# A change to a kernel

A Trainium2 kernel in Tile. Each change is traced through the code before it is run; then its result is given, and at the end why.

## The inputs

From the reference program:

~~~python
D_MODEL = 2048
BATCH = 1
SEQ = 256
DEPTH = 1
S5_WIDTH = D_MODEL // 2
S5_GROUP = 16
S5_GROUPS = S5_WIDTH // S5_GROUP
S5_STATE = 64
DT_MIN = 1e-3
DT_MAX = 1e-1
S5_MAX_RE = -1e-4
HGRN_WIDTH = D_MODEL // 2
HGRN_EXPAND = 128
HGRN_HEADS = HGRN_WIDTH // HGRN_EXPAND
HGRN_HEAD_DIM = HGRN_EXPAND
HGRN_CHUNK = 64
D_FF = 5632
CONV_WIDTH = 3
RMS_EPS = 1e-6
N_IN = S5_WIDTH + 4 * HGRN_WIDTH + 2 * D_MODEL
kernel_name = 'hybrid_s5_hgrn2_gated_merge_block'
_first_inputs = setup_inputs
_narrow_inputs = setup_inputs
~~~

The reference program's inputs, by name, type and shape:

~~~text
x: float32 [1, 256, 2048]
ln_mix_g: float32 [1, 2048]
w_in: float32 [1, 2048, 9216]
s5_a_re: float32 [1, 64, 64]
s5_a_im: float32 [1, 64, 64]
s5_log_dt: float32 [1, 64]
s5_b_re: float32 [1, 64, 64, 16]
s5_b_im: float32 [1, 64, 64, 16]
s5_c_re: float32 [1, 64, 16, 64]
s5_c_im: float32 [1, 64, 16, 64]
s5_d: float32 [1, 64, 16]
s5_w_glu: float32 [1, 1024, 1024]
s5_b_glu: float32 [1, 1024]
w_proj_s5: float32 [1, 1024, 2048]
hgrn_lb_logits: float32 [2, 1024]
hgrn_norm_g: float32 [1, 1024]
w_proj_hgrn: float32 [1, 1024, 2048]
w_out: float32 [1, 2048, 2048]
ln_ffn_g: float32 [1, 2048]
w_up: float32 [1, 2048, 11264]
conv_w: float32 [1, 3, 11264]
conv_b: float32 [1, 11264]
w_down: float32 [1, 5632, 2048]
ln_final_g: float32 [2048]
~~~

## The kernel

This version passes the check below. Parts that the changes do not touch are left out, as marked.

~~~python
import math
from contextlib import ExitStack
import numpy as np
import concourse.bass as bass
import concourse.tile as tile
from concourse import mybir
from concourse._compat import with_exitstack
F32 = mybir.dt.float32
F32R = mybir.dt.float32r
I32 = mybir.dt.int32
U8 = mybir.dt.uint8
AF = mybir.ActivationFunctionType
ALU = mybir.AluOpType
P = 128
D = 2048
T = 256
NKC = D // P
WID = 1024
NF = 5632
EPS = 1e-6
S5_MAX_RE = -1e-4
TWO_PI = float(np.nextafter(np.float32(2 * math.pi), np.float32(0)))
HALF_PI = float(np.float32(math.pi / 2))
ROUND = 12582912.0
ROUND12 = 3072.0
C_ID, C_IOTA, C_IOTA16, C_GG, C_CM = 0, 128, 144, 160, 162
C_N = 166
LEVELS = (1, 2, 4, 8, 16, 32, 64)
# ... lines 29 to 44 left out
def _inv_two_pi():
    parts, rest = [], 1.0 / (2.0 * math.pi)
    for _ in range(3):
        e = math.floor(math.log2(rest))
        q = 2.0 ** (e - 11)
        v = math.floor(rest / q) * q
        parts.append(v)
        rest -= v
    return parts
# ... lines 54 to 61 left out
):
    nc = tc.nc
    V, A, G, S, PE = nc.vector, nc.scalar, nc.gpsimd, nc.sync, nc.tensor
    LA = 2
    LOAD_AHEAD = 6
    CREDIT = 1.4
    cst = ctx.enter_context(tc.tile_pool(name="cst", bufs=1))
    wp = ctx.enter_context(tc.tile_pool(name="wp", bufs=1))
    up = ctx.enter_context(tc.tile_pool(name="up", bufs=1))
    tp = ctx.enter_context(tc.tile_pool(name="tp", bufs=1))
    psm = ctx.enter_context(tc.tile_pool(name="psm", bufs=2, space=bass.MemoryType.PSUM))
    psb = ctx.enter_context(tc.tile_pool(name="psb", bufs=1, space=bass.MemoryType.PSUM))
    psx = ctx.enter_context(tc.tile_pool(name="psx", bufs=2, space=bass.MemoryType.PSUM))
    dram = ctx.enter_context(tc.tile_pool(name="dram", bufs=1, space=bass.MemoryType.DRAM))
    N_UNITS = 26
    uid = [0]
    def unit(dt=F32):
        uid[0] += 1
        return up.tile([P, 1024], dt, tag="u4", name=f"u{uid[0]}", bufs=N_UNITS)
    def tmp(dt=F32):
        uid[0] += 1
        return tp.tile([P, 512], dt, tag="tmp", name=f"t{uid[0]}", bufs=6)
    def reload_tile():
        uid[0] += 1
        return tp.tile([P, 512], F32, tag="rl", name=f"rl{uid[0]}", bufs=2)
    def scratch():
        uid[0] += 1
        return dram.tile([P, 512], F32, name=f"d{uid[0]}")
    def axbank():
        uid[0] += 1
        return psx.tile([P, 512], F32, tag="ax", name=f"ax{uid[0]}")
    def v3(t, n):
        return t.rearrange("p (a b) -> p a b", a=n)
    class Chunks:
        def __init__(self, n, dt=F32):
            self.units = [unit(dt) for _ in range(n // 4)]
        def at(self, k, n=1):
            return self.units[k // 4][:, (k % 4) * T:(k % 4 + n) * T]
    cf = cst.tile([P, C_N], F32, name="cf")
    S.dma_start(out=cf, in_=cst_f)
    ident = cf[:, C_ID:C_ID + P]
    x_tok = [[unit() for _ in range(2)] for _ in range(2)]
# ... lines 104 to 111 left out
    packA, packB = pack[0:104, 0:P], pack[0:64, P:2 * P]
    packC = [pack[0:P if i < 2 else 96, (2 + i) * P:(3 + i) * P] for i in range(3)]
    def rows(ap):
        return ap.rearrange("o (r c) -> (o r) c", c=P)
    A.dma_start(out=packA[0:16, :], in_=rows(ln_mix_g))
    A.dma_start(out=packA[16:32, :], in_=rows(lb_logits))
    G.dma_start(out=packA[32:40, :], in_=s5_d.rearrange("o (r g) c -> (o r) (g c)", g=8))
    G.dma_start(out=packA[40:48, :], in_=rows(b_glu))
    G.dma_start(out=packA[48:56, :], in_=rows(norm_g))
    A.dma_start(out=packA[56:72, :], in_=rows(ln_ffn_g))
    A.dma_start(out=packA[72:104, :], in_=a_re.rearrange("o (q g) p -> (o q) (g p)", g=2))
    A.dma_start(out=packB[0:32, :], in_=a_im.rearrange("o (q g) p -> (o q) (g p)", g=2))
    ldt = pack[0:64, 5 * P:5 * P + 2]
    G.dma_start(out=ldt[32:64, :], in_=log_dt.rearrange("o (q g) -> (o q) g", g=2))
    cw_rows = conv_w.rearrange("o j (r c) -> (o j r) c", c=P)
    G.dma_start(out=packC[0], in_=cw_rows[0:128, :])
    G.dma_start(out=packC[1], in_=cw_rows[128:256, :])
    G.dma_start(out=packC[2][0:8, :], in_=cw_rows[256:264, :])
    G.dma_start(out=packC[2][8:96, :], in_=rows(conv_b))
    masks = cst.tile([P, len(LEVELS), P], U8, name="masks")
    mraw = unit()
    G.dma_start(out=v3(mraw[:, 0:len(LEVELS) * P], len(LEVELS)), in_=cst_m)
    G.tensor_copy(masks, v3(mraw[:, 0:len(LEVELS) * P], len(LEVELS)))
    ones = cst.tile([P, P], F32, name="ones")
    G.memset(ones, 1.0)
    epsc = cst.tile([P, 1], F32, name="epsc")
    G.memset(epsc, EPS)
    halfpi = cst.tile([P, 1], F32, name="halfpi")
    G.memset(halfpi, HALF_PI)
    colA = cst.tile([P, 104], F32, name="colA")
    colB = cst.tile([P, 64], F32, name="colB")
    colC = cst.tile([P, 352], F32, name="colC")
    g_mix = colA[:, 0:16]
    d_col = colA[:, 32:40]
    bglu_col = colA[:, 40:48]
    ng_col = colA[:, 48:56]
    g_ffn = colA[:, 56:72]
    lb_col = cst.tile([P, 8], F32, name="lb_col")
    oml_col = cst.tile([P, 8], F32, name="oml_col")
    def conv_col(j, n):
        return colC[:, j * 88 + n:j * 88 + n + 1]
# ... lines 153 to 155 left out
    jobs = [0]
    def weight_step(src, mm, need=None, extra_load=None):
        st = Step()
        st.src, st.mm, st.need, st.extra_load = src, mm, need, extra_load
        st.after = None
        steps.append(st)
        return st
    def load_step(st):
        uid[0] += 1
        st.w = wp.tile([P, 1024], F32, tag="wr", name=f"wr{uid[0]}", bufs=4)
        S.dma_start(out=v3(st.w, st.src.shape[1]), in_=st.src)
    def split_step(st):
        uid[0] += 1
        st.wh = wp.tile([P, 1024], F32R, tag="wh", name=f"wh{uid[0]}", bufs=LA + 1)
        st.wl = wp.tile([P, 1024], F32R, tag="wl", name=f"wl{uid[0]}", bufs=LA + 1)
        A.copy(st.wh, st.w)
        V.tensor_tensor(out=st.wl, in0=st.w, in1=st.wh.bitcast(F32), op=ALU.subtract)
    def split_pair(hi, lo, src):
        A.copy(hi, src)
        V.tensor_tensor(out=lo, in0=src, in1=hi.bitcast(F32), op=ALU.subtract)
    def new_job():
        jobs[0] += 1
        return jobs[0]
    def mm_bank():
        uid[0] += 1
        return psm.tile([P, 2, 512], F32, tag="mm", name=f"mm{uid[0]}")
    def fm_job(wap, c0, nkc, xs, epi, need=None, extra_load=None):
        job = new_job()
        box = {}
        ng = nkc // 4
        for g in range(ng):
            def mm(st, g=g):
                if g == 0:
                    box["ps"] = mm_bank()
                ps = box["ps"]
                wh, wl = v3(st.wh, 4), v3(st.wl, 4)
                for j in range(2):
                    for k in range(4):
                        kc = 4 * g + k
                        xh, xl = xs(kc)
                        cols = slice(j * P, (j + 1) * P)
                        first, last = kc == 0, kc == nkc - 1
                        PE.matmul(ps[:, j, :T], wh[:, k, cols], xh, start=first, stop=False)
                        PE.matmul(ps[:, j, :T], wh[:, k, cols], xl, start=False, stop=False)
                        PE.matmul(ps[:, j, :T], wl[:, k, cols], xh, start=False, stop=last)
            src = wap[0, g * 512:(g + 1) * 512, c0:c0 + 256].rearrange("(k p) c -> p k c", p=P)
            st = weight_step(src, mm, need(g) if need else None, extra_load if g == 0 else None)
        st.after = (job, lambda: epi(box["ps"]))
        return job
    def tm_job(wap, c0, width, nkc, kper, xs, epi, need=None, extra_load=None):
        job = new_job()
        box = {}
        ng = nkc // kper
        for g in range(ng):
            def mm(st, g=g):
                if g == 0:
                    box["ps"] = mm_bank()
                ps = box["ps"]
                wh, wl = v3(st.wh, kper), v3(st.wl, kper)
                for k in range(kper):
                    kc = kper * g + k
                    xh, xl = xs(kc)
                    first, last = kc == 0, kc == nkc - 1
                    for j in range(2):
                        tok = slice(j * P, (j + 1) * P)
                        o = ps[:, j, :width]
                        PE.matmul(o, xh[:, tok], wh[:, k, :], start=first, stop=False)
                        PE.matmul(o, xl[:, tok], wh[:, k, :], start=False, stop=False)
                        PE.matmul(o, xh[:, tok], wl[:, k, :], start=False, stop=last)
            src = wap[0, g * kper * P:(g + 1) * kper * P, c0:c0 + width].rearrange("(k p) c -> p k c", p=P)
            st = weight_step(src, mm, need(g) if need else None, extra_load if g == 0 else None)
        st.after = (job, lambda: epi(box["ps"]))
        return job
    def rstd_of(dst, ssum, n, scale):
        v = cst.tile([P, n], F32, tag=f"rs_v{n}", name=f"rsv{uid[0]}")
        s = cst.tile([P, n], F32, tag=f"rs_s{n}", name=f"rss{uid[0]}")
        uid[0] += 1
        A.activation(out=s, in_=ssum, func=AF.Sqrt, bias=epsc, scale=scale)
        V.tensor_scalar(out=v, in0=ssum, scalar1=scale, scalar2=EPS, op0=ALU.mult, op1=ALU.add)
        V.reciprocal(out=dst, in_=s)
        V.tensor_tensor(out=s, in0=dst, in1=dst, op=ALU.mult)
        V.tensor_tensor(out=s, in0=s, in1=v, op=ALU.mult)
        V.tensor_scalar(out=s, in0=s, scalar1=-0.5, scalar2=1.5, op0=ALU.mult, op1=ALU.add)
        V.tensor_tensor(out=dst, in0=dst, in1=s, op=ALU.mult)
    def broadcast_rows(dst, r):
        ax = axbank()
        for j in range(2):
            dg = tp.tile([P, P], F32, tag="dg", name=f"dg{uid[0]}", bufs=2)
            uid[0] += 1
            V.tensor_scalar(out=dg, in0=ident, scalar1=r[:, j:j + 1], scalar2=None, op0=ALU.mult)
            PE.matmul(ax[:, j * P:(j + 1) * P], ones, dg, start=True, stop=True)
        V.tensor_copy(dst, ax[:, :T])
    hT_h = wp.tile([P, NKC, T], F32R, tag="actH", name="hT_h")
    hT_l = wp.tile([P, NKC, T], F32R, tag="actL", name="hT_l")
    R_bc = cst.tile([P, T], F32, name="R_bc")
    xT_dram = [scratch() for _ in range(8)]
    def x_phase():
        ss = cst.tile([P, 2, 4], F32, name="ss_x")
        for c in range(2):
            for j in range(2):
                for h in range(2):
                    junk = tmp()
                    A.activation(out=junk, in_=x_tok[j][c][:, h * 512:(h + 1) * 512], func=AF.Square,
                                 accum_out=ss[:, j, 2 * c + h:2 * c + h + 1])
        ssum = cst.tile([P, 2], F32, name="ssum_x")
        V.tensor_reduce(out=ssum, in_=ss, axis=mybir.AxisListType.X, op=ALU.add)
        r = cst.tile([P, 2], F32, name="r_x")
        rstd_of(r, ssum, 2, 1.0 / D)
        broadcast_rows(R_bc, r)
        ax = axbank()
        PE.transpose(ax[:, 0:104], packA, ident[:104, :104])
        V.tensor_copy(colA, ax[:, 0:104])
        for kp in range(8):
            ax = axbank()
            for a in range(2):
                kc = 2 * kp + a
                for j in range(2):
                    PE.transpose(ax[:, a * T + j * P:a * T + (j + 1) * P],
                                 x_tok[j][kc // 8][:, (kc % 8) * P:(kc % 8 + 1) * P], ident)
            xt = tmp()
            A.copy(xt, ax)
            A.dma_start(out=xT_dram[kp], in_=xt)
            h32 = tmp()
            for a in range(2):
                kc = 2 * kp + a
                V.scalar_tensor_tensor(out=h32[:, a * T:(a + 1) * T], in0=ax[:, a * T:(a + 1) * T],
                                       scalar=g_mix[:, kc:kc + 1], in1=R_bc, op0=ALU.mult, op1=ALU.mult)
            split_pair(hT_h[:, 2 * kp:2 * kp + 2, :], hT_l[:, 2 * kp:2 * kp + 2, :], v3(h32, 2))
    def xs_h(kc):
        return hT_h[:, kc, :], hT_l[:, kc, :]
    u_t = Chunks(8)
    act = {}
    def ensure(name, n=8):
        if name not in act:
            act[name] = Chunks(n)
        return act[name]
    def epi_u(p):
        def epi(ps):
            A.copy(v3(u_t.at(2 * p, 2), 2), ps[:, :, :T])
        return epi
    def epi_q(p):
        def epi(ps):
            A.activation(out=v3(ensure("q").at(2 * p, 2), 2), in_=ps[:, :, :T], func=AF.Silu)
        return epi
    def epi_f(p):
        def epi(ps):
            f, k = ensure("f"), ensure("k")
            t1, t2 = tmp(), tmp()
            A.activation(out=v3(t1, 2), in_=ps[:, :, :T], func=AF.Sigmoid)
            A.activation(out=v3(t2, 2), in_=ps[:, :, :T], func=AF.Sigmoid, scale=-1.0)
            for a in range(2):
                n = 2 * p + a
                A.activation(out=f.at(n), in_=t1[:, a * T:(a + 1) * T], func=AF.Identity,
                             scale=oml_col[:, n:n + 1], bias=lb_col[:, n:n + 1])
                A.activation(out=k.at(n), in_=t2[:, a * T:(a + 1) * T], func=AF.Copy, scale=oml_col[:, n:n + 1])
        return epi
    def epi_spill(dst, func):
        def epi(ps):
            t = tmp()
            A.activation(out=v3(t, 2), in_=ps[:, :, :T], func=func)
            A.dma_start(out=dst, in_=t)
        return epi
    def epi_v(p):
        def epi(ps):
            if "v" not in act:
                act["v"] = [unit(), unit()]
            for j in range(2):
                A.copy(act["v"][j][:, p * 256:(p + 1) * 256], ps[:, j, :256])
        return epi
    g_dram = [scratch() for _ in range(4)]
    gs_dram = [scratch() for _ in range(8)]
    gh_dram = [scratch() for _ in range(8)]
    for p in range(4):
        fm_job(w_in, 0 + 256 * p, 16, xs_h, epi_u(p))
    for p in range(4):
        fm_job(w_in, 1024 + 256 * p, 16, xs_h, epi_q(p))
    for p in range(4):
        fm_job(w_in, 4096 + 256 * p, 16, xs_h, epi_spill(g_dram[p], AF.Silu))
    for p in range(4):
        fm_job(w_in, 2048 + 256 * p, 16, xs_h, epi_f(p))
    for p in range(8):
        fm_job(w_in, 5120 + 256 * p, 16, xs_h, epi_spill(gs_dram[p], AF.Sigmoid))
    for p in range(4):
        tm_job(w_in, 3072 + 256 * p, 256, 16, 4, xs_h, epi_v(p))
    for p in range(8):
        fm_job(w_in, 7168 + 256 * p, 16, xs_h, epi_spill(gh_dram[p], AF.Sigmoid))
    def sp_tiles():
        store = unit()
        n = [0]
        def new(dt=F32):
            i = n[0]
            n[0] += 1
            assert i < 32
            t = store[:, i * 32:(i + 1) * 32]
            return t if dt == F32 else t.bitcast(dt)
        return new
    def exp_parts(new, xin):
        w = xin.shape[1]
        def nw(dt=F32):
            return new(dt)[:, 0:w]
        xc, n, t, r, e, si = nw(), nw(), nw(), nw(), nw(), nw(I32)
        V.tensor_scalar(out=xc, in0=xin, scalar1=-88.0, scalar2=88.3, op0=ALU.max, op1=ALU.min)
        V.tensor_scalar(out=n, in0=xc, scalar1=1.4426950408889634, scalar2=ROUND, op0=ALU.mult, op1=ALU.add)
        V.tensor_scalar(out=n, in0=n, scalar1=-ROUND, scalar2=None, op0=ALU.add)
        V.scalar_tensor_tensor(out=r, in0=n, scalar=-0.693359375, in1=xc, op0=ALU.mult, op1=ALU.add)
        V.scalar_tensor_tensor(out=r, in0=n, scalar=2.12194440e-4, in1=r, op0=ALU.mult, op1=ALU.add)
        V.tensor_scalar(out=t, in0=r, scalar1=1.9875691500e-4, scalar2=1.3981999507e-3, op0=ALU.mult, op1=ALU.add)
# ... lines 363 to 365 left out
        V.tensor_tensor(out=t, in0=t, in1=r, op=ALU.mult)
        V.tensor_tensor(out=t, in0=t, in1=r, op=ALU.mult)
        V.tensor_tensor(out=e, in0=t, in1=r, op=ALU.add)
        V.tensor_scalar(out=si, in0=n, scalar1=127.0, scalar2=8388608.0, op0=ALU.add, op1=ALU.mult)
        return e, si.bitcast(F32)
    def side_s5():
        V.tensor_copy(packB[32:64, :].rearrange("q (g p) -> q g p", g=2),
                      ldt[32:64, :].unsqueeze(2).to_broadcast([32, 2, 64]))
        ax = axbank()
        PE.transpose(ax[:, 0:64], packB, ident[:64, :64])
        V.tensor_copy(colB, ax[:, 0:64])
        ax = axbank()
# ... lines 378 to 385 left out
        V.tensor_tensor(out=m, in0=l0, in1=l1, op=ALU.max)
        z = new()[:, 0:16]
        V.tensor_tensor(out=z[:, 0:8], in0=l0, in1=m, op=ALU.subtract)
        V.tensor_tensor(out=z[:, 8:16], in0=l1, in1=m, op=ALU.subtract)
        e, s = exp_parts(new, z)
        V.scalar_tensor_tensor(out=z, in0=e, scalar=1.0, in1=s, op0=ALU.add, op1=ALU.mult)
        V.tensor_tensor(out=e0, in0=z[:, 0:8], in1=z[:, 8:16], op=ALU.add)
        V.reciprocal(out=e1, in_=e0)
        V.tensor_tensor(out=lb_col, in0=z[:, 0:8], in1=e1, op=ALU.mult)
        V.tensor_scalar(out=oml_col, in0=lb_col, scalar1=-1.0, scalar2=1.0, op0=ALU.mult, op1=ALU.add)
# ... lines 396 to 399 left out
        V.tensor_scalar(out=lam_re, in0=colA[:, 72:104], scalar1=S5_MAX_RE, scalar2=None, op0=ALU.min)
        e, s = exp_parts(new, colB[:, 32:64])
        V.scalar_tensor_tensor(out=dt_, in0=e, scalar=1.0, in1=s, op0=ALU.add, op1=ALU.mult)
        V.tensor_tensor(out=la, in0=lam_re, in1=dt_, op=ALU.mult)
        V.tensor_tensor(out=th, in0=lam_im, in1=dt_, op=ALU.mult)
        yield 2.5
        e, s = exp_parts(new, la)
        mag_c = cst.tile([P, 32], F32, name="mag")
        V.scalar_tensor_tensor(out=mag_c, in0=e, scalar=1.0, in1=s, op0=ALU.add, op1=ALU.mult)
        V.tensor_tensor(out=em1, in0=e, in1=s, op=ALU.mult)
        V.scalar_tensor_tensor(out=em1, in0=s, scalar=-1.0, in1=em1, op0=ALU.add, op1=ALU.add)
# ... lines 411 to 413 left out
        t1, thh, thl, hi, lo, ph, pr = (new2() for _ in range(7))
        V.tensor_scalar(out=t1, in0=th, scalar1=4097.0, scalar2=None, op0=ALU.mult)
        V.tensor_tensor(out=thh, in0=t1, in1=th, op=ALU.subtract)
        V.tensor_tensor(out=thh, in0=t1, in1=thh, op=ALU.subtract)
        V.tensor_tensor(out=thl, in0=th, in1=thh, op=ALU.subtract)
        for i, (src, c) in enumerate(((thh, c1), (thh, c2), (thl, c1))):
# ... lines 420 to 430 left out
        V.scalar_tensor_tensor(out=lo, in0=thl, scalar=c2, in1=lo, op0=ALU.mult, op1=ALU.add)
        V.scalar_tensor_tensor(out=lo, in0=th, scalar=c3, in1=lo, op0=ALU.mult, op1=ALU.add)
        V.tensor_scalar(out=pr, in0=hi, scalar1=ROUND, scalar2=ROUND, op0=ALU.add, op1=ALU.subtract)
        V.tensor_tensor(out=hi, in0=hi, in1=pr, op=ALU.subtract)
        yield 2.5
        V.tensor_tensor(out=ph, in0=hi, in1=lo, op=ALU.add)
        V.tensor_scalar(out=pr, in0=ph, scalar1=-0.5, scalar2=0.5, op0=ALU.max, op1=ALU.min)
        sn, sh, cm1, nr, ni, den, cr, ci = (new2() for _ in range(8))
        A.activation(out=sn, in_=pr, func=AF.Sin, scale=TWO_PI)
        A.activation(out=sh, in_=pr, func=AF.Sin, scale=TWO_PI / 2)
        V.tensor_tensor(out=sh, in0=sh, in1=sh, op=ALU.mult)
        V.tensor_scalar(out=cm1, in0=sh, scalar1=-2.0, scalar2=None, op0=ALU.mult)
# ... lines 443 to 458 left out
        AB = unit()
# ... lines 460 to 473 left out
        BB = unit()
# ... lines 475 to 486 left out
        CT = {}
        for nm, src, col in (("r", c_re, C_CM), ("i", c_im, C_CM + 2)):
# ... lines 489 to 491 left out
            X = unit()
# ... lines 493 to 500 left out
            for half in range(2):
# ... lines 502 to 505 left out
                sl = slice(half * 512, half * 512 + 512)
                A.copy(CT[nm][:, sl], ax)
                if nm == "r":
                    A.mul(CT["nr"][:, sl], ax, -1.0)
            yield 0.2
        zmat = [tp.tile([P, 640], F32, tag="zu", name=f"zmat{i}", bufs=3) for i in range(2)]
        for i in range(2):
            G.memset(zmat[i], 0.0)
        def tables(ct):
            w, r = unit(), unit()
            q0 = 4 * ct
            w4 = w.rearrange("p (q i j) -> p q i j", q=4, i=16)
            V.tensor_tensor(out=w4, in0=tabA[:, q0:q0 + 4, :].unsqueeze(3).to_broadcast([P, 4, 16, 16]),
                            in1=tabB[:, q0:q0 + 4, :].unsqueeze(2).to_broadcast([P, 4, 16, 16]), op=ALU.add)
            V.tensor_scalar(out=r, in0=w, scalar1=ROUND, scalar2=ROUND, op0=ALU.add, op1=ALU.subtract)
            V.tensor_tensor(out=w, in0=w, in1=r, op=ALU.subtract)
            sn, cs = unit(), unit()
            A.activation(out=r, in_=w, func=AF.Abs)
            A.activation(out=sn, in_=w, func=AF.Sin, scale=TWO_PI)
            A.activation(out=cs, in_=r, func=AF.Sin, scale=-TWO_PI, bias=halfpi)
            return sn, cs
        def b_place(ct):
            for i, bb in enumerate((bb_r, bb_i)):
                zv = v3(zmat[i], 4)
                for h in range(2):
                    V.tensor_scalar(out=zv[:, :, 16 * h:16 * h + 16], in0=bb[:, 4 * ct:4 * ct + 4, :],
                                    scalar1=cf[:, C_GG + h:C_GG + h + 1], scalar2=None, op0=ALU.mult)
        def b_trans(ct):
            Bh, Bl = unit(F32R), unit(F32R)
            for i in range(2):
                ax = axbank()
                for qq in range(4):
                    PE.transpose(ax[:, qq * P:(qq + 1) * P], zmat[i][:, qq * P:(qq + 1) * P], ident)
                split_pair(Bh[:, i * 512:(i + 1) * 512], Bl[:, i * 512:(i + 1) * 512], ax)
            ul = unit(F32R)
            split_pair(ul[:, 0:T], ul[:, T:2 * T], u_t.at(ct))
            return Bh, Bl, ul
        def b_proj(Bh, Bl, ul, pair):
            bu = psb.tile([P, 2, 512], F32, tag="bu", name=f"bu{uid[0]}")
            uid[0] += 1
            uh, ulo = ul[:, 0:T], ul[:, T:2 * T]
            for a in range(2):
                for i in range(2):
                    qq = 2 * pair + a
                    c = slice(i * 512 + qq * P, i * 512 + (qq + 1) * P)
                    o = bu[:, a, i * T:(i + 1) * T]
                    PE.matmul(o, Bh[:, c], uh, start=True, stop=False)
                    PE.matmul(o, Bh[:, c], ulo, start=False, stop=False)
                    PE.matmul(o, Bl[:, c], uh, start=False, stop=True)
            return bu
        tab = tables(0)
        b_place(0)
        yield 3.5
        Bm = b_trans(0)
        yield 1.6
        for ct in range(8):
            rot = []
            sn, cs = tab
            for pair in range(2):
                bu = b_proj(*Bm, pair)
                yield 0.0
                if pair == 1 and ct < 7:
                    b_place(ct + 1)
                    tab = tables(ct + 1)
                    yield 3.2
                b4 = bu.rearrange("p a (c t) -> p a c t", c=2)
                csb = v3(cs, 4)[:, 2 * pair:2 * pair + 2, :].unsqueeze(2).to_broadcast([P, 2, 2, T])
                snb = v3(sn, 4)[:, 2 * pair:2 * pair + 2, :].unsqueeze(2).to_broadcast([P, 2, 2, T])
                m1, m2, m3 = unit(), unit(), unit()
                def f4(t):
                    return t.rearrange("p (a c t) -> p a c t", a=2, c=2)
                V.tensor_tensor(out=f4(m1), in0=b4, in1=csb, op=ALU.mult)
                V.tensor_tensor(out=f4(m2), in0=b4, in1=snb, op=ALU.mult)
                yield 2.3
                V.tensor_tensor(out=f4(m1)[:, :, 0, :], in0=f4(m1)[:, :, 0, :], in1=f4(m2)[:, :, 1, :], op=ALU.add)
                V.tensor_tensor(out=f4(m1)[:, :, 1, :], in0=f4(m1)[:, :, 1, :], in1=f4(m2)[:, :, 0, :],
                                op=ALU.subtract)
                for a in range(2):
                    q = 4 * ct + 2 * pair + a
                    for i in range(2):
                        sl = slice(a * 512 + i * T, a * 512 + (i + 1) * T)
                        V.tensor_tensor_scan(out=m2[:, sl], data0=mag_c[:, q:q + 1].to_broadcast([P, T]),
                                             data1=m1[:, sl], initial=0.0, op0=ALU.mult, op1=ALU.add)
                yield 2.6
                V.tensor_tensor(out=f4(m1), in0=f4(m2), in1=csb, op=ALU.mult)
                V.tensor_tensor(out=f4(m3), in0=f4(m2), in1=snb, op=ALU.mult)
                rot.append((m1, m3))
                yield 2.3
                if pair == 1 and ct < 7:
                    Bm = b_trans(ct + 1)
                    yield 1.6
            ax = axbank()
# ... lines 598 to 606 left out
            if ct % 4 == 3:
# ... lines 608 to 610 left out
                split_pair(zh, zl, un)
                act.setdefault("z", []).append((zh, zl))
                yield 1.5
            yield 0.4
    def side_hgrn():
        q, k, f = act["q"], act["k"], act["f"]
        PM, TM = {}, {}
        for hg in range(2):
            Q, K, F = q.units[hg], k.units[hg], f.units[hg]
            for hp in range(2):
                PM[hg, hp] = unit()
        def pview(hg, hp):
            return PM[hg, hp][:, 0:768].rearrange("p (h x t) -> p h x t", h=2, x=3)
        def scores(hg, hp):
            ax = axbank()
            Qv, Kv = v3(q.units[hg], 4), v3(k.units[hg], 4)
            for a in range(2):
                for j in range(2):
                    h = 2 * hp + a
                    c = (2 * a + j) * P
                    PE.matmul(ax[:, c:c + P], Kv[:, h, j * P:(j + 1) * P], Qv[:, h, j * P:(j + 1) * P],
                              start=True, stop=True)
            return ax.rearrange("p (h x t) -> p h x t", h=2, x=2)
# ... lines 634 to 644 left out
        TS = [unit(), unit()]
# ... lines 646 to 679 left out
        oss = cst.tile([P, 16], F32, name="o_ss")
# ... lines 681 to 699 left out
        rs = cst.tile([P, 16], F32, name="o_rs")
# ... lines 701 to 725 left out
    def pair_of(name):
        def xs(kc):
            hi, lo = act[name][kc // 4]
            c = slice((kc % 4) * T, (kc % 4 + 1) * T)
            return hi[:, c], lo[:, c]
        return xs
    def epi_glu(p):
        def epi(ps):
            if "z2" not in act:
                act["z2"] = [(unit(F32R), unit(F32R)) for _ in range(2)]
            t = tmp()
            for a in range(2):
                A.activation(out=t[:, a * T:(a + 1) * T], in_=ps[:, a, :T], func=AF.Sigmoid,
                             bias=bglu_col[:, 2 * p + a:2 * p + a + 1])
            z2 = tmp()
            V.tensor_tensor(out=z2, in0=t, in1=u_t.at(2 * p, 2), op=ALU.mult)
            hi, lo = act["z2"][p // 2]
            c = slice((p % 2) * 512, (p % 2 + 1) * 512)
            split_pair(hi[:, c], lo[:, c], z2)
# ... lines 745 to 749 left out
    box = {}
    def load_into(key, src):
        def f():
            box[key] = reload_tile()
            S.dma_start(out=box[key], in_=src)
        return f
    def epi_ps5(p):
        def epi(ps):
            m = ensure("m1", 16)
            V.tensor_tensor(out=v3(m.at(2 * p, 2), 2), in0=ps[:, :, :T], in1=v3(box["gs", p], 2), op=ALU.mult)
        return epi
    def epi_phg(p):
        def epi(ps):
            if "m" not in act:
                act["m"] = [(unit(F32R), unit(F32R)) for _ in range(4)]
            m = act["m1"].at(2 * p, 2)
            t = tmp()
            V.tensor_tensor(out=v3(t, 2), in0=ps[:, :, :T], in1=v3(box["gh", p], 2), op=ALU.mult)
            V.tensor_tensor(out=t, in0=t, in1=m, op=ALU.add)
            hi, lo = act["m"][p // 2]
            c = slice((p % 2) * 512, (p % 2 + 1) * 512)
            split_pair(hi[:, c], lo[:, c], t)
        return epi
# ... lines 773 to 780 left out
    ss2 = cst.tile([P, 2, 8], F32, name="ss2")
    def epi_out(p):
        def epi(ps):
            if p == 0:
                act["gh"] = wp.tile([P, NKC, T], F32R, tag="actH", name="x2g_h")
                act["gl"] = wp.tile([P, NKC, T], F32R, tag="actL", name="x2g_l")
                x2tok.extend([[unit(), unit()] for _ in range(2)])
            x2 = tmp()
            V.tensor_tensor(out=v3(x2, 2), in0=ps[:, :, :T], in1=v3(box["xT", p], 2), op=ALU.add)
            for a in range(2):
                n = 2 * p + a
                xa = x2[:, a * T:(a + 1) * T]
                A.activation(out=act["gh"][:, n, :], in_=xa, func=AF.Copy, scale=g_ffn[:, n:n + 1])
                V.scalar_tensor_tensor(out=act["gl"][:, n, :], in0=xa, scalar=g_ffn[:, n:n + 1],
                                       in1=act["gh"][:, n, :].bitcast(F32), op0=ALU.mult, op1=ALU.subtract)
            def second():
                ax = axbank()
                for j in range(2):
                    for a in range(2):
                        PE.transpose(ax[:, (2 * j + a) * P:(2 * j + a + 1) * P],
                                     x2[:, a * T + j * P:a * T + (j + 1) * P], ident)
                for j in range(2):
                    dst = x2tok[j][p // 4][:, (p % 4) * 256:(p % 4 + 1) * 256]
                    A.copy(dst, ax[:, j * 256:(j + 1) * 256])
                    junk = tmp()
                    A.activation(out=junk[:, 0:256], in_=dst, func=AF.Square, accum_out=ss2[:, j, p:p + 1])
                if p == 7:
                    ssum = cst.tile([P, 2], F32, name="ssum_2")
                    V.tensor_reduce(out=ssum, in_=ss2, axis=mybir.AxisListType.X, op=ALU.add)
                    r = cst.tile([P, 2], F32, name="r_2")
                    rstd_of(r, ssum, 2, 1.0 / D)
                    act["R2"] = cst.tile([P, T], F32, name="R2_bc")
                    broadcast_rows(act["R2"], r)
            return second
# ... lines 815 to 819 left out
    NUB = 3
    ubufs = []
    ubi = [0]
    gates = {}
    def xs_x2(kc):
        return act["gh"][:, kc, :], act["gl"][:, kc, :]
    def epi_up(p, half):
        def epi(ps):
            if len(ubufs) < NUB:
                ubufs.append(tp.tile([P, 2, 2 + T], F32, tag="zu", name=f"ub{len(ubufs)}", bufs=3))
                G.memset(ubufs[-1][:, :, 0:2], 0.0)
            ub = ubufs[ubi[0] % NUB]
            ubi[0] += 1
            V.tensor_tensor(out=ub[:, :, 2:2 + T], in0=ps[:, :, :T],
                            in1=act["R2"].unsqueeze(1).to_broadcast([P, 2, T]), op=ALU.mult)
            acc = tmp()
            for a in range(2):
                n = half * 44 + 2 * p + a
                av = acc[:, a * T:(a + 1) * T]
                A.activation(out=av, in_=ub[:, a, 0:T], func=AF.Identity, scale=conv_col(0, n), bias=colC[:, 264 + n:265 + n])
                V.scalar_tensor_tensor(out=av, in0=ub[:, a, 1:1 + T], scalar=conv_col(1, n), in1=av, op0=ALU.mult, op1=ALU.add)
                V.scalar_tensor_tensor(out=av, in0=ub[:, a, 2:2 + T], scalar=conv_col(2, n), in1=av, op0=ALU.mult, op1=ALU.add)
            if half == 0:
                A.activation(out=acc, in_=acc, func=AF.Silu)
                gates[p] = acc
            else:
                g = gates.pop(p)
                V.tensor_tensor(out=acc, in0=acc, in1=g, op=ALU.mult)
                if p % 2 == 0:
                    act.setdefault("a", []).append((unit(F32R), unit(F32R)))
                hi, lo = act["a"][p // 2]
                c = slice((p % 2) * 512, (p % 2 + 1) * 512)
                split_pair(hi[:, c], lo[:, c], acc)
        return epi
# ... lines 854 to 858 left out
    ss3 = cst.tile([P, 2, 4], F32, name="ss3")
    gfin = {}
    def load_gfin(b):
        def f():
            gfin[b] = reload_tile()
            S.dma_start(out=gfin[b], in_=ln_final_g[b * 512:(b + 1) * 512].unsqueeze(0).partition_broadcast(P))
        return f
    def epi_down(b):
        def epi(ps):
            for j in range(2):
                xv = x2tok[j][b // 2][:, (b % 2) * 512:(b % 2 + 1) * 512]
                V.tensor_tensor(out=xv, in0=ps[:, j, :], in1=xv, op=ALU.add)
                junk = tmp()
                A.activation(out=junk, in_=xv, func=AF.Square, accum_out=ss3[:, j, b:b + 1])
                V.tensor_tensor(out=xv, in0=xv, in1=gfin[b], op=ALU.mult)
            if b == 3:
                ssum = cst.tile([P, 2], F32, name="ssum_3")
                V.tensor_reduce(out=ssum, in_=ss3, axis=mybir.AxisListType.X, op=ALU.add)
                r = cst.tile([P, 2], F32, name="r_3")
                rstd_of(r, ssum, 2, 1.0 / D)
                for c in range(2):
                    for j in range(2):
                        xv = x2tok[j][c]
                        if j == 0:
                            V.tensor_scalar(out=xv, in0=xv, scalar1=r[:, j:j + 1], scalar2=None, op0=ALU.mult)
                        else:
                            A.activation(out=xv, in_=xv, func=AF.Copy, scale=r[:, j:j + 1])
                        (S if j == 0 else A).dma_start(out=out[0, j * P:(j + 1) * P, c * 1024:(c + 1) * 1024], in_=xv)
        return epi
    for b in range(4):
        tm_job(w_down, 512 * b, 512, 44, 2, pair_of("a"), epi_down(b),
               need=lambda g: up_jobs[g], extra_load=load_gfin(b))
    later = []
    done = set()
    def run_later(upto=None, i=None):
        while later:
            due, job, fn = later[0]
            if not ((upto is not None and job <= upto) or (i is not None and due <= i)):
                break
            later.pop(0)
            nxt = fn()
            if nxt is not None:
                later.append((due + 1, job, nxt))
                later.sort(key=lambda e: (e[0], e[1]))
    sides = [["s5", side_s5, None], ["hgrn", side_hgrn, None]]
    credit = [0.0]
    U_DONE = 16
    HG_READY = 96
    def side_run(i, force=None):
        while sides:
            name, fn, gen = sides[0]
            if force is None and credit[0] <= 0:
                return
            if force is not None and force in done:
                return
            if name == "hgrn" and force is None and i < HG_READY:
                credit[0] = 0.0
                return
            if gen is None:
                gen = sides[0][2] = fn()
            try:
                credit[0] -= next(gen)
            except StopIteration:
                done.add(name)
                sides.pop(0)
    for i in range(min(LOAD_AHEAD, len(steps))):
        load_step(steps[i])
    x_phase()
    for i in range(LA):
        split_step(steps[i])
    for i, st in enumerate(steps):
# ... lines 930 to 941 left out
        st.mm(st)
        if st.after is not None:
            job, fn = st.after
            later.append((i + 1, job, fn))
        if i >= U_DONE or not sides or sides[0][0] != "s5":
            credit[0] = min(credit[0] + CREDIT, 6.0)
            side_run(i)
    run_later(i=len(steps) + 10)
_INS = ['x', 'ln_mix_g', 'w_in', 's5_a_re', 's5_a_im', 's5_log_dt', 's5_b_re', 's5_b_im', 's5_c_re', 's5_c_im',
        's5_d', 's5_w_glu', 's5_b_glu', 'w_proj_s5', 'hgrn_lb_logits', 'hgrn_norm_g', 'w_proj_hgrn',
        'w_out', 'ln_ffn_g', 'w_up', 'conv_w', 'conv_b', 'w_down', 'ln_final_g']
_OUTS = [((1, 256, 2048), 'float32')]
def kernel(**inputs):
# ... lines 955 to 963 left out
    for name, a in named:
        arrays[f"in_{name}_dram"] = a
        args.append(nc.dram_tensor(f"in_{name}_dram", a.shape, _mybir.dt.from_np(a.dtype), kind="ExternalInput").ap())
    for i, (shape, dtype) in enumerate(_OUTS):
        dt = _mybir.dt.from_np(_np.dtype(dtype))
        args.append(nc.dram_tensor(f"out_{i}_dram", shape, dt, kind="ExternalOutput").ap())
# ... lines 970 to 975 left out
~~~

## The check

Each version is built for the chip and then run in the instruction-level simulator with its race detector on. The run must end, and the outputs must be finite and agree with the reference within bounds. A version can fail by a data race, a semaphore race, a deadlock, NaN or inf, wrong values, a read of memory that it has not written, or a refusal by the build. The simulator fills memory that was never written with NaN and refuses most reads of bytes that still belong to an earlier tile. Tile gives a tile its slot at its first write; tiles of one tag take their slots in the order in which the code first writes them, while other ready work may be reordered; a deadlock over slots is found when the kernel is built.

## Change 1, to the kernel above

~~~diff
--- before.py
+++ after.py
@@ -212,13 +212,13 @@
                     box["ps"] = mm_bank()
                 ps = box["ps"]
                 wh, wl = v3(st.wh, kper), v3(st.wl, kper)
-                for k in range(kper):
-                    kc = kper * g + k
-                    xh, xl = xs(kc)
-                    first, last = kc == 0, kc == nkc - 1
-                    for j in range(2):
-                        tok = slice(j * P, (j + 1) * P)
-                        o = ps[:, j, :width]
+                for j in range(2):
+                    tok = slice(j * P, (j + 1) * P)
+                    o = ps[:, j, :width]
+                    for k in range(kper):
+                        kc = kper * g + k
+                        xh, xl = xs(kc)
+                        first, last = kc == 0, kc == nkc - 1
                         PE.matmul(o, xh[:, tok], wh[:, k, :], start=first, stop=False)
                         PE.matmul(o, xl[:, tok], wh[:, k, :], start=False, stop=False)
                         PE.matmul(o, xh[:, tok], wl[:, k, :], start=False, stop=last)
@@ -250,37 +250,46 @@
     R_bc = cst.tile([P, T], F32, name="R_bc")
     xT_dram = [scratch() for _ in range(8)]
     def x_phase():
+        warm = cst.tile([P, 1], F32, name="warm")
+        A.activation(out=warm, in_=epsc, func=AF.Sqrt)
+        ax = axbank()
+        PE.transpose(ax[:, 0:104], packA, ident[:104, :104])
+        V.tensor_copy(colA, ax[:, 0:104])
         ss = cst.tile([P, 2, 4], F32, name="ss_x")
-        for c in range(2):
+        xT = Chunks(NKC)
+        for c in range(4):
             for j in range(2):
-                for h in range(2):
-                    junk = tmp()
-                    A.activation(out=junk, in_=x_tok[j][c][:, h * 512:(h + 1) * 512], func=AF.Square,
-                                 accum_out=ss[:, j, 2 * c + h:2 * c + h + 1])
+                xc = x_tok[j][c // 2][:, (c % 2) * 512:(c % 2 + 1) * 512]
+                junk = tmp()
+                acc = ss[:, j, c:c + 1]
+                if j == 0:
+                    A.activation(out=junk, in_=xc, func=AF.Square, accum_out=acc)
+                else:
+                    V.scalar_tensor_tensor(out=junk, in0=xc, scalar=1.0, in1=xc, op0=ALU.mult, op1=ALU.mult,
+                                           accum_out=acc)
+            for b in range(2):
+                kp = 2 * c + b
+                ax = axbank()
+                for a in range(2):
+                    kc = 2 * kp + a
+                    for j in range(2):
+                        PE.transpose(ax[:, a * T + j * P:a * T + (j + 1) * P],
+                                     x_tok[j][kc // 8][:, (kc % 8) * P:(kc % 8 + 1) * P], ident)
+                A.copy(xT.at(2 * kp, 2), ax)
         ssum = cst.tile([P, 2], F32, name="ssum_x")
         V.tensor_reduce(out=ssum, in_=ss, axis=mybir.AxisListType.X, op=ALU.add)
         r = cst.tile([P, 2], F32, name="r_x")
         rstd_of(r, ssum, 2, 1.0 / D)
         broadcast_rows(R_bc, r)
-        ax = axbank()
-        PE.transpose(ax[:, 0:104], packA, ident[:104, :104])
-        V.tensor_copy(colA, ax[:, 0:104])
         for kp in range(8):
-            ax = axbank()
-            for a in range(2):
-                kc = 2 * kp + a
-                for j in range(2):
-                    PE.transpose(ax[:, a * T + j * P:a * T + (j + 1) * P],
-                                 x_tok[j][kc // 8][:, (kc % 8) * P:(kc % 8 + 1) * P], ident)
-            xt = tmp()
-            A.copy(xt, ax)
-            A.dma_start(out=xT_dram[kp], in_=xt)
             h32 = tmp()
             for a in range(2):
                 kc = 2 * kp + a
-                V.scalar_tensor_tensor(out=h32[:, a * T:(a + 1) * T], in0=ax[:, a * T:(a + 1) * T],
+                V.scalar_tensor_tensor(out=h32[:, a * T:(a + 1) * T], in0=xT.at(kc),
                                        scalar=g_mix[:, kc:kc + 1], in1=R_bc, op0=ALU.mult, op1=ALU.mult)
             split_pair(hT_h[:, 2 * kp:2 * kp + 2, :], hT_l[:, 2 * kp:2 * kp + 2, :], v3(h32, 2))
+        for kp in range(8):
+            G.dma_start(out=xT_dram[kp], in_=xT.at(2 * kp, 2))
     def xs_h(kc):
         return hT_h[:, kc, :], hT_l[:, kc, :]
     u_t = Chunks(8)
@@ -508,9 +517,12 @@
                 if nm == "r":
                     A.mul(CT["nr"][:, sl], ax, -1.0)
             yield 0.2
-        zmat = [tp.tile([P, 640], F32, tag="zu", name=f"zmat{i}", bufs=3) for i in range(2)]
-        for i in range(2):
-            G.memset(zmat[i], 0.0)
+        zmat = unit()
+        G.memset(zmat, 0.0)
+        Bhl = [[unit(F32R) for _ in range(2)] for _ in range(2)]
+        for pr_ in Bhl:
+            for t_ in pr_:
+                G.tensor_copy(t_, zmat)
         def tables(ct):
             w, r = unit(), unit()
             q0 = 4 * ct
@@ -526,17 +538,19 @@
             return sn, cs
         def b_place(ct):
             for i, bb in enumerate((bb_r, bb_i)):
-                zv = v3(zmat[i], 4)
+                zv = zmat[:, i * P:(i + 1) * P].rearrange("p (q h c) -> p q h c", q=4, h=2)
                 for h in range(2):
-                    V.tensor_scalar(out=zv[:, :, 16 * h:16 * h + 16], in0=bb[:, 4 * ct:4 * ct + 4, :],
+                    V.tensor_scalar(out=zv[:, :, h, :], in0=bb[:, 4 * ct:4 * ct + 4, :],
                                     scalar1=cf[:, C_GG + h:C_GG + h + 1], scalar2=None, op0=ALU.mult)
         def b_trans(ct):
-            Bh, Bl = unit(F32R), unit(F32R)
+            Bh, Bl = Bhl[ct % 2]
+            ax = axbank()
             for i in range(2):
-                ax = axbank()
-                for qq in range(4):
-                    PE.transpose(ax[:, qq * P:(qq + 1) * P], zmat[i][:, qq * P:(qq + 1) * P], ident)
-                split_pair(Bh[:, i * 512:(i + 1) * 512], Bl[:, i * 512:(i + 1) * 512], ax)
+                PE.transpose(ax[:, i * P:(i + 1) * P], zmat[:, i * P:(i + 1) * P], ident)
+            for qq in range(4):
+                rs_ = slice(32 * qq, 32 * qq + 32)
+                c = slice(qq * P, (qq + 1) * P)
+                split_pair(v3(Bh, 2)[rs_, :, c], v3(Bl, 2)[rs_, :, c], v3(ax[:, 0:2 * P], 2)[rs_])
             ul = unit(F32R)
             split_pair(ul[:, 0:T], ul[:, T:2 * T], u_t.at(ct))
             return Bh, Bl, ul
@@ -556,6 +570,7 @@
         tab = tables(0)
         b_place(0)
         yield 3.5
+        yield "u"
         Bm = b_trans(0)
         yield 1.6
         for ct in range(8):
@@ -826,7 +841,7 @@
     def epi_up(p, half):
         def epi(ps):
             if len(ubufs) < NUB:
-                ubufs.append(tp.tile([P, 2, 2 + T], F32, tag="zu", name=f"ub{len(ubufs)}", bufs=3))
+                ubufs.append(tp.tile([P, 2, 2 + T], F32, tag="zu", name=f"ub{len(ubufs)}", bufs=NUB))
                 G.memset(ubufs[-1][:, :, 0:2], 0.0)
             ub = ubufs[ubi[0] % NUB]
             ubi[0] += 1
@@ -871,19 +886,22 @@
                 junk = tmp()
                 A.activation(out=junk, in_=xv, func=AF.Square, accum_out=ss3[:, j, b:b + 1])
                 V.tensor_tensor(out=xv, in0=xv, in1=gfin[b], op=ALU.mult)
+            if b == 2:
+                warm = cst.tile([P, 1], F32, name="warm3")
+                A.activation(out=warm, in_=epsc, func=AF.Sqrt)
             if b == 3:
                 ssum = cst.tile([P, 2], F32, name="ssum_3")
                 V.tensor_reduce(out=ssum, in_=ss3, axis=mybir.AxisListType.X, op=ALU.add)
                 r = cst.tile([P, 2], F32, name="r_3")
                 rstd_of(r, ssum, 2, 1.0 / D)
-                for c in range(2):
-                    for j in range(2):
-                        xv = x2tok[j][c]
-                        if j == 0:
+                for j in range(2):
+                    for c in range(4):
+                        xv = x2tok[j][c // 2][:, (c % 2) * 512:(c % 2 + 1) * 512]
+                        if c % 2 == 0:
                             V.tensor_scalar(out=xv, in0=xv, scalar1=r[:, j:j + 1], scalar2=None, op0=ALU.mult)
                         else:
                             A.activation(out=xv, in_=xv, func=AF.Copy, scale=r[:, j:j + 1])
-                        (S if j == 0 else A).dma_start(out=out[0, j * P:(j + 1) * P, c * 1024:(c + 1) * 1024], in_=xv)
+                        (S if c % 2 == 0 else A).dma_start(out=out[0, j * P:(j + 1) * P, c * 512:(c + 1) * 512], in_=xv)
         return epi
     for b in range(4):
         tm_job(w_down, 512 * b, 512, 44, 2, pair_of("a"), epi_down(b),
@@ -900,13 +918,13 @@
             if nxt is not None:
                 later.append((due + 1, job, nxt))
                 later.sort(key=lambda e: (e[0], e[1]))
-    sides = [["s5", side_s5, None], ["hgrn", side_hgrn, None]]
+    sides = [["s5", side_s5, None, None], ["hgrn", side_hgrn, None, None]]
     credit = [0.0]
-    U_DONE = 16
-    HG_READY = 96
+    S5_START = 2
+    HG_READY = 66
     def side_run(i, force=None):
         while sides:
-            name, fn, gen = sides[0]
+            name, fn, gen, _ = sides[0]
             if force is None and credit[0] <= 0:
                 return
             if force is not None and force in done:
@@ -916,8 +934,17 @@
                 return
             if gen is None:
                 gen = sides[0][2] = fn()
+            if sides[0][3] == "u":
+                if i <= 16:
+                    credit[0] = min(credit[0], 0.0)
+                    return
+                sides[0][3] = None
             try:
-                credit[0] -= next(gen)
+                c = next(gen)
+                if c == "u":
+                    sides[0][3] = c
+                else:
+                    credit[0] -= c
             except StopIteration:
                 done.add(name)
                 sides.pop(0)
@@ -943,7 +970,7 @@
         if st.after is not None:
             job, fn = st.after
             later.append((i + 1, job, fn))
-        if i >= U_DONE or not sides or sides[0][0] != "s5":
+        if i >= S5_START:
             credit[0] = min(credit[0] + CREDIT, 6.0)
             side_run(i)
     run_later(i=len(steps) + 10)
~~~

### Trace

1. The diff's hunks in order:
- `tm_job`: loops swapped, `j` outside `k`; touches the two banks of `ps`.
- `x_phase`: `warm` added, the `packA` transpose moved up, squares split between A and V, `xT = Chunks(NKC)` (four `u4` units), spills moved to G.
- `side_s5`: `zmat` leaves tag `zu` for one `u4` unit; `Bhl` is four `u4` units, zeroed by G.
- `b_place`/`b_trans`: compact placement, two transposes, four 32-row splits.
- `yield "u"` and its gate in `side_run`; `S5_START = 2`, `HG_READY = 66`.
- `epi_up`: `bufs=NUB`, still 3.
- `epi_down`: a warm-up Sqrt, output in 512-column pieces.

2. `tm_job`. For `j=0`, g=0, k=0 the matmul has `start=True`; the last k of the last g has `stop=last`. `ps` is [P,2,512] fp32, so each `j` owns a 2 KiB bank. The Trainium skill's PSUM page limits the clear to the bank holding the output, so group j=1's start leaves bank 0's bits alone. Sound.

3. `x_phase` shapes. For c=0, `xc` is columns 0:512 of `x_tok[j][0]`; c=3 gives 512:1024 of `x_tok[j][1]`. The eight cells of `ss` are all written. kp=2c+b runs 0..7, kc = 0..15. `xT.at(2*kp, 2)` for kp=7 is unit 3, columns 512:1024, matching the [P,512] `ax`. `h32` reads `xT.at(kc)`, written by `A.copy`. `g_mix` comes from `colA`, now filled earlier, and `packA` rows 0:104 are all covered by the listed loads. V's two inputs start at partition 0. The spills read `xT` in SBUF, which a DMA may do. All of this closes.

4. Does the compact B placement keep its meaning? Before, a 160-column pitch cut at a 128-column pitch put block qq at rows 32qq after the transpose. Now column q*32+h*16+c transposes to the same row. `v3(Bh, 2)[rs_, :, c]` is [32,2,128], equal in shape to `v3(ax[:, 0:2 * P], 2)[rs_]`. Rows outside the block come from `G.tensor_copy(t_, zmat)`, written while all 1024 columns of `zmat` are zero and before `b_place(0)`. G touches only SBUF. `Bhl[ct % 2]` alternates, and `b_trans(ct + 1)` writes the other pair. Values hold.

5. Does the gate let `b_trans(0)` read unwritten `u_t`? The u jobs take 4 jobs x 4 steps, 0..15; the last epilogue is queued with due 16. The gate returns for i<=16, so the earliest read is emitted at i=17. Where `run_later` is called in the loop is left out. Nothing printed points to trouble.

6. Slots of `u4`: `N_UNITS = 26` is unchanged, but five units (`zmat`, four `Bhl`) now live from before the first ct trip into the seventh. Formerly `zmat` sat in `zu`, and `Bh, Bl` were units that could be freed once `b_proj` of pair 1 had read them. A count is needed.

7. Units that outlive a ct trip: `u_t` 2; `AB` 1 (the printed `tabA`/`tabB` shapes imply it backs them); `BB` 1 (likewise for `bb_r`, `bb_i`); `CT` "r", "i", "nr" 3, since `sl` spans 1024 columns. The assignments of these are partly left out, but their uses are printed. Sum 7.

8. Units of the projections: `q`, `f`, `k` are `Chunks(8)`, 2 each; `v` is 2. `side_hgrn` reads q, k and f, and it is `sides[1]`, started only after "s5" is popped. None of these can be released before s5 ends. Sum 8 once written.

9. When are they written relative to ct? Steps: u 0-15, q 16-31, g 32-47, f 48-63, gs 64-95, v 96-111. One ct costs 2*(2.3+2.6+2.3)+3.2+1.6+0.4 = 19.6 credits at 1.4 a step, 14 steps, starting at 17 at the earliest. Step 64 falls in about ct 3; step 100, the first `epi_v`, in about ct 5 or 6. Total is about 157 credits, ending near step 129 at the earliest. So q, f, k are held by ct 4 and v by ct 6. A forced run is in left-out lines, but no printed consumer before the v steps needs s5 finished.

10. The ct trip itself at pair 1, when `m3` is first written: current `sn, cs` 2, counted together (`snb` is still to be read); next `tab` 2; pair 0's `m1, m3` in `rot` 2; pair 1's `m1, m2, m3` 3. Sum 9. After ct 3, `zh, zl` add 2. The printed `epi_glu` reads `u_t` after s5, so `u_t` stays.

11. Old version at that point, with v: 7+8+9+2 = 26, exactly `N_UNITS`. Then `b_trans` adds Bh, Bl, ul (3) after `m2` and the current `sn, cs` (3) go: again 26. The count therefore agrees with the passing constant.

12. New version: 26+5 = 31. Without v, at ct 4: 7+6+9+2+5 = 29. Even at ct 3 before z, with q, f, k: 27. Can a slot be freed instead? `rot` is consumed after both pairs, `sn` by the very multiplication that writes `m3`, `zmat` and `Bhl` by later `b_trans`/`b_proj`, q/f/k/v by hgrn. Each release lies behind the blocked write in the data flow or in a tag's order of first writes, which follows code order, so reordering cannot free these.

13. `xT`'s four units are freed by the G DMAs early and do not add to this. Output pieces: four 512-column DMAs per j cover 2048 columns, each after its scale. `epi_up`: `zu` now holds only the three `ub` tiles. Both are sound.

14. Weighing: arithmetic, layout and ordering hold. The one fault is slot demand of 27 to 31 against 26 in the s5 loop, with every holder waiting on work behind the blocked write. A scheduling deadlock over tag `u4`, found when the kernel is built, is the forecast; the remaining doubt is in the left-out allocations of `side_s5`.

Verdict before the run: it deadlocks (chance of passing: 13 in 100).

### Result

The version deadlocked.

~~~text
DeadlockException: Deadlock detected!
Tile rl671_6383 (needed by I-6384, InstDMACopy from kernel.py::769) is waiting for a slot of tag 'rl' of pool 'tp' (bufs=2); all of that tag's slots are held by rl651_6221, rl663_6304.
Tile mm466_4351 (needed by I-4352, InstMatmult from kernel.py::222) is waiting for a slot of tag 'mm' of pool 'psm' (bufs=2); all of that tag's slots are held by mm438_4057, mm454_4217.
Tile wh468_4378 (needed by I-4380, InstTensorCopy from kernel.py::171) is waiting for a slot of tag 'wh' of pool 'wp' (bufs=3); all of that tag's slots are held by wh461_4279, wh463_4309, wh465_4345.
Tile wr467_4376 (needed by I-4377, InstDMACopy from kernel.py::166) is waiting for a slot of tag 'wr' of pool 'wp' (bufs=4); all of that tag's slots are held by wr455_4242, wr460_4277, wr462_4307, wr464_4343.
Tile u406_3738 (needed by I-3741, InstTensorTensor from kernel.py::593) is waiting for a slot of tag 'u4' of pool 'up' (bufs=26); all of that tag's slots are held by u110_814, u136_1059, u137_1060, u144_1110, u147_1123, u148_1125, u149_1126, u150_1127, u151_1128, u158_1153, u159_1154, u15_132, u16_133, u272_2367, u273_2368, u274_2369, u275_2370, u344_3103, u345_3104, u374_3432, u375_3433, u381_3483, u383_3485, u399_3672, u400_3673, u405_3737.
If the tiles on a line above must be live at the same time, raise bufs= for their tag or give some of them another tag.
  line 997, in kernel: with _tile.TileContext(nc) as tc:
~~~

## Trying a fix

Step 12 found this: `u406` is `m2` at `ct` 4, pair 1, refused with all 26 `u4` slots held, `u147` to `u151` being `zmat` and `Bhl`. The `rl`, `mm`, `wh` and `wr` lines likely only follow. A repair must return five slots at the peak.

~~~diff
--- before.py
+++ after.py
@@ -518,10 +518,11 @@
                     A.mul(CT["nr"][:, sl], ax, -1.0)
             yield 0.2
-        zmat = unit()
+        zmat = tp.tile([P, 2 * P], F32, tag="zu", name="zmat", bufs=3)
         G.memset(zmat, 0.0)
-        Bhl = [[unit(F32R) for _ in range(2)] for _ in range(2)]
-        for pr_ in Bhl:
-            for t_ in pr_:
-                G.tensor_copy(t_, zmat)
+        Bh = unit(F32R)
+        Bl = [tp.tile([P, 512], F32R, tag="zu", name=f"Bl{i}", bufs=3) for i in range(2)]
+        for t_ in (Bh[:, 0:512], Bh[:, 512:1024], Bl[0], Bl[1]):
+            for h in range(2):
+                G.tensor_copy(t_[:, h * 256:(h + 1) * 256], zmat)
         def tables(ct):
             w, r = unit(), unit()
@@ -544,5 +545,4 @@
                                     scalar1=cf[:, C_GG + h:C_GG + h + 1], scalar2=None, op0=ALU.mult)
         def b_trans(ct):
-            Bh, Bl = Bhl[ct % 2]
             ax = axbank()
             for i in range(2):
@@ -551,5 +551,7 @@
                 rs_ = slice(32 * qq, 32 * qq + 32)
                 c = slice(qq * P, (qq + 1) * P)
-                split_pair(v3(Bh, 2)[rs_, :, c], v3(Bl, 2)[rs_, :, c], v3(ax[:, 0:2 * P], 2)[rs_])
+                for i in range(2):
+                    split_pair(Bh[rs_, i * 512 + qq * P:i * 512 + (qq + 1) * P], Bl[i][rs_, c],
+                               ax[rs_, i * P:(i + 1) * P])
             ul = unit(F32R)
             split_pair(ul[:, 0:T], ul[:, T:2 * T], u_t.at(ct))
@@ -566,5 +568,5 @@
                     PE.matmul(o, Bh[:, c], uh, start=True, stop=False)
                     PE.matmul(o, Bh[:, c], ulo, start=False, stop=False)
-                    PE.matmul(o, Bl[:, c], uh, start=False, stop=True)
+                    PE.matmul(o, Bl[i][:, qq * P:(qq + 1) * P], uh, start=False, stop=True)
             return bu
         tab = tables(0)
@@ -587,5 +589,5 @@
                 csb = v3(cs, 4)[:, 2 * pair:2 * pair + 2, :].unsqueeze(2).to_broadcast([P, 2, 2, T])
                 snb = v3(sn, 4)[:, 2 * pair:2 * pair + 2, :].unsqueeze(2).to_broadcast([P, 2, 2, T])
-                m1, m2, m3 = unit(), unit(), unit()
+                m1, m2 = unit(), unit()
                 def f4(t):
                     return t.rearrange("p (a c t) -> p a c t", a=2, c=2)
@@ -604,6 +606,6 @@
                 yield 2.6
                 V.tensor_tensor(out=f4(m1), in0=f4(m2), in1=csb, op=ALU.mult)
-                V.tensor_tensor(out=f4(m3), in0=f4(m2), in1=snb, op=ALU.mult)
-                rot.append((m1, m3))
+                V.tensor_tensor(out=f4(m2), in0=f4(m2), in1=snb, op=ALU.mult)
+                rot.append((m1, m2))
                 yield 2.3
                 if pair == 1 and ct < 7:
~~~

`zmat` and both `Bl` halves fit the three existing `zu` slots, free before the `ub` tiles. Only `Bh` stays in `u4`, and the in-place product drops `m3`, so the pair-1 peak equals that of the passing version at no extra space. One `Bh`/`Bl` set suffices because `b_trans` follows the last `b_proj`. Risks are a left-out use of `m3` and an unseen fault in the earlier start of `side_hgrn`. Chance of passing: 77 in 100.

The patched version passed the check.

The pass confirms that the named slots were the fault, in the check alone, as the patched version was not run on a chip. It cures the fault and gives up the alternation `Bhl[ct % 2]`: `b_trans(ct + 1)` now waits for this trip's last `b_proj`. "A repair must return five slots at the peak" is too strong: by the holders, likely four would do. That `m3` had no left-out use was a guess, and it held.

## Why change 1 failed

The rule: a tile gets its slot at its first write, so at each first write the tag's `bufs` must cover the new tile and every tile already written whose release lies behind that write in the data flow or in the tag's order of first writes. Before the change `zmat` sat in tag `zu` and `Bh, Bl = unit(F32R), unit(F32R)` were released each trip. That likely left 23 tiles at `m3` of `ct` 4, pair 1, or 25 with v live, within `N_UNITS`.

On a chip. The build stops while the instructions are being ordered, so no program exists and nothing reaches a chip.

The trace in hindsight. Steps 6 and 12 decided it: five long-lived units against 26. Some totals are likely one too high. Step 10 counts the current `cs`, whose last read, by the product into `m1`, comes before `m3` is first written, so its "Sum 9" is 8. Hence step 11, "26, exactly `N_UNITS`", is likely 25; step 12's "31", "29" and "27" are 30, 28 and 26, and step 14's "27 to 31" is 26 to 30. So "Even at ct 3 before z" needs just 26, which fits; the block likely came at ct 4. It was met at `m2`, not at the `m3` that steps 10 and 12 name. v is likely not among the holders. The doubt of step 14 about left-out allocations is settled: the tag did run out.

To carry over. When a change moves tiles into a shared tag or makes its tiles live longer, recount that tag's live tiles at each first write of the fullest trip, including tiles held for later consumers, against its `bufs`.
